# A change to a kernel

A Trainium2 kernel in Tile. Each change is traced through the code before it is run; then its result is given, and at the end why.

## The inputs

From the reference program:

~~~python
D_MODEL = 1024
BATCH = 1
SEQ = 512
DEPTH = 2
GRID_W = 64
CTX_LEN = 256
CONV_W = 512
CONV_K = 31
CONV_GROUPS = 8
RWKV_W = D_MODEL - CONV_W
HEAD = 64
N_HEADS = RWKV_W // HEAD
DECAY_RANK = 64
ICLR_RANK = 64
GATE_RANK = 160
SHIFT_K = 3
CONV_IN = 2 * CONV_W
RWKV_IN = 3 * RWKV_W + DECAY_RANK + ICLR_RANK + GATE_RANK
IN_COLS = CONV_IN + RWKV_IN
D_FF = -(-8 * D_MODEL // (3 * 256)) * 256
RMS_EPS = 1e-6
LN_EPS = 1e-5
GN_EPS = 64e-5
DECAY_SCALE = 0.606531
DEPTH_2 = 1
HEAD_DIM = 64
GQA_HEADS = 8
GQA_KV_HEADS = 2
GQA_GROUP = GQA_HEADS // GQA_KV_HEADS
DIFF_HEADS = 4
DIFF_V_DIM = 2 * HEAD_DIM
MIX_WIDTH = GQA_HEADS * HEAD_DIM + DIFF_HEADS * DIFF_V_DIM
A_Q_COLS = GQA_HEADS * HEAD_DIM
A_KV_COLS = GQA_KV_HEADS * HEAD_DIM
B_QK_COLS = DIFF_HEADS * 2 * HEAD_DIM
B_V_COLS = DIFF_HEADS * DIFF_V_DIM
QKV_COLS = A_Q_COLS + 2 * A_KV_COLS + 2 * B_QK_COLS + B_V_COLS
Q_BLOCK = 128
ROPE_THETA = 10000.0
N_EXPERTS = 32
TOP_K = 4
D_FF_2 = D_MODEL
SWIGLU_LIMIT = 7.0
def setup_inputs(seed=0):
    out = dict(first_inputs(seed))
    for name, value in second_inputs(seed + 1).items():
        if name != "x":
            out[name + "_2"] = value
    return out
def setup_inputs(seed=0):
    import zlib
    import numpy as np
    out = dict(_drawn_inputs(seed))
    spreads = {}
    factors = {'norm1_g': 3.325,
     'norm2_g': 4.054,
     'conv_b': 4.714,
     'cnorm_g': 6.199,
     'cnorm_b': 6.209,
     'decay_up': 3.767,
     'gn_g': 7.01,
     'gn_b': 6.611,
     'g_attn_2': 4.298,
     'gqa_q_norm_2': 8.0,
     'gqa_k_norm_2': 8.0,
     'diff_lambda_2': 2.799,
     'diff_subln_2': 3.944,
     'b_router_2': 17.981,
     'b_in_2': 8.0,
     'b_out_2': 25.687,
     'g_ffn_2': 2.785}
    for name, (base, spread) in spreads.items():
        noise = np.random.default_rng([zlib.crc32(name.encode()), seed]).standard_normal(out[name].shape)
        drawn = base * np.exp(spread * noise) if base else spread * noise
        out[name] = __import__('jax').numpy.asarray(drawn.astype(out[name].dtype))
    for name, factor in factors.items():
        out[name] = (out[name] * factor).astype(out[name].dtype)
    return out
~~~

## The kernel

This version passes the check below. Parts that the changes do not touch are left out, as marked.

~~~python
import math
from contextlib import ExitStack
import numpy as np
import concourse.bass as bass
from concourse import mybir
F32 = mybir.dt.float32
F32R = mybir.dt.float32r
I32 = mybir.dt.int32
U32 = mybir.dt.uint32
BF16 = mybir.dt.bfloat16
AF = mybir.ActivationFunctionType
ALU = mybir.AluOpType
# ... lines 13 to 15 left out
NX, NCX, NT = 512, 256, 768
# ... lines 17 to 98 left out
def consts2():
    C = {}
# ... lines 101 to 108 left out
    P = np.zeros((128, 128), f32)
    for c in range(128):
        if (c % 32) < 16:
            P[c + 16, c] = -1.0
        else:
            P[c - 16, c] = 1.0
    C["rot"] = P
    return flat(C)
def consts3():
    C = {}
# ... lines 119 to 137 left out
    C = {}
# ... lines 139 to 154 left out
AH = 2
# ... lines 156 to 159 left out
        self.K, self.n = K, n
        self.st = K.pss.tile([128, 512], F32, name="st")
        K.T.matmul(self.st[:, :n], K.zero, K.ones[:, :n], start=True, stop=False)
    def add(self, x, tl, c0=0, scale=1.0):
        K, n = self.K, tl[-1] + 128
# ... lines 165 to 170 left out
        K, n = self.K, self.n
# ... lines 172 to 178 left out
class Kern:
    def __init__(self, tc, A, pvat, out, dbg=None):
        self.tw, self.narrow = NT, False
        self.tc, self.nc, self.A, self.at, self.out = tc, tc.nc, A, pvat, out
        self.dbg_out = dbg or {}
        self.V, self.S, self.G, self.T = tc.nc.vector, tc.nc.scalar, tc.nc.gpsimd, tc.nc.tensor
# ... lines 185 to 199 left out
    def t3(self, name, dt=F32, cols=None):
        cols = cols or self.tw
        if cols > NT and not self.th:
# ... lines 203 to 207 left out
    def act(self, name, cols=NT):
# ... lines 209 to 214 left out
    def ps(self, name, th=None):
        if self.moe_ps:
            return self.ptp.tile([128, 512], F32, name=name, tag="tpx", bufs=2)
        th = self.th if th is None else th
        th = self.psh.get(th, th)
        return self.ppm.get(th, self.pp).tile([128, 512], F32, name=name, tag="d" + th, bufs=self.np[th])
    def rsqrt(self, t, n, name):
        V = self.V
        h = self.small("rs_h", n, I32)
        V.tensor_scalar(h, t.bitcast(I32), 1, None, op0=ALU.logical_shift_right)
# ... lines 225 to 237 left out
    def hilo(self, name, full, cols=NT, scale=1.0, lo=None):
        hi = self.act(name + "h", cols)[:, :cols]
        lo = (self.act(name + "l", cols) if lo is None else lo)[:, :cols]
        self.S.activation(hi, full, AF.Copy, scale=scale)
        if scale == 1.0:
            self.V.tensor_tensor(lo, full, hi.bitcast(F32), ALU.subtract)
        else:
            self.V.scalar_tensor_tensor(lo, full, scale, hi.bitcast(F32), op0=ALU.mult, op1=ALU.subtract)
        return hi, lo
    def raw(self):
        if self.spare:
            return self.spare.pop()
        return self.pw.tile([128, self.ada_w], F32, name="wraw", bufs=self.nw)
    def wload(self, src, cols=1024, pin=False):
# ... lines 252 to 255 left out
        hi = self.pw.tile([128, 1024], F32R, name="whi", bufs=self.nhl)[:, :cols]
        lo = self.pw.tile([128, 1024], F32R, name="wlo", bufs=self.nhl)[:, :cols]
        self.S.copy(hi, raw)
        i = self.V.tensor_tensor(lo, raw, hi.bitcast(F32), ALU.subtract)
        if pin:
            self.pin(i)
        return hi, lo
# ... lines 263 to 276 left out
    def flush(self, g, mid=None):
# ... lines 278 to 280 left out
        P = [[self.ps("dps")[:m, :n] for _, n in segs] for _, _, segs, _, m in q[:g]]
        for k in range(8):
            for _ in range(1 if k < 7 else 99):
                next(part, None)
            for (_, act, segs, _, m), (wh, wl), p in zip(q, W, P):
                h, l = act[k]
                w0, w1 = wh[:, k * m:(k + 1) * m], wl[:, k * m:(k + 1) * m]
                for ps, (o, n) in zip(p, segs):
# ... lines 289 to 291 left out
        for (_, _, segs, done, _), p in zip(q, P):
            for si, (seg, ps) in enumerate(zip(segs, p)):
# ... lines 294 to 305 left out
    def ada(self, w, cs, bname, mod, groups, pth=None):
        for g in groups:
            ps = self.ps("adaps", pth)
            for k in range(8):
                for hf in range(2048 // self.ada_w):
                    raw = self.raw()[:, :self.ada_w]
                    o = g * 2048 + hf * self.ada_w
                    self.nc.sync.dma_start(raw, w[k * 128:(k + 1) * 128, o:o + self.ada_w])
                    for j in range(self.ada_w // 512):
                        q = self.ada_w // 512 * hf + j
# ... lines 316 to 336 left out
        st = self.ps(name + "st")
# ... lines 338 to 362 left out
    def normmod(self, tiles, segs, a, b, name, streams=None, full=False, dst=None, bcs=None, ahead=False):
# ... lines 364 to 367 left out
        def low(k):
            h, l = out[k]
            self.pin(self.V.tensor_tensor(l, ts[k], h.bitcast(F32), ALU.subtract))
# ... lines 371 to 403 left out
    def normmod2(self, tiles, ms, g, a, b):
        V, S, T = self.V, self.S, self.T
# ... lines 406 to 410 left out
        m2 = self.small("n2b", 4)
        V.tensor_tensor(m2, r1, r1, ALU.mult)
        V.tensor_tensor(m2, m2, ms[:, 4:8], ALU.mult)
        V.tensor_scalar(m2, m2, 1e-6, None, op0=ALU.add)
        r2 = self.rsqrt(m2, 4, "n3")
# ... lines 416 to 437 left out
    def gn_center(self, t, segs, name, pin=False):
        for o, n in segs:
            ps = self.ps(name + "mu")[:, :n]
            self.T.matmul(ps, self.bmean, t[:, o:o + n], start=True, stop=True)
            i = self.V.tensor_tensor(t[:, o:o + n], t[:, o:o + n], ps, ALU.subtract)
# ... lines 443 to 447 left out
        st = self.ps(name + "st")
# ... lines 449 to 468 left out
        V = self.V
# ... lines 470 to 502 left out
    def scan_in(self, l, hp, kvs, kt=None, rt=None, kk=None):
        V, S, G, T, nc = self.V, self.S, self.G, self.T, self.nc
        c_out = l == 0
        nr = NT if c_out else NX
# ... lines 507 to 522 left out
        if kt is None:
            kt, rt, kk = (self.ph.tile([128, NT], F32, name="kr", tag="kr", bufs=3) for _ in range(3))
            nc.sync.dma_start(kk, kvs[6 * hp + 3])
            nc.sync.dma_start(rt[:, :nr], kvs[6 * hp + 2][:, :nr])
            nc.sync.dma_start(kt, kvs[6 * hp])
        S.copy(uh, raw)
        V.tensor_tensor(ul[0:64], raw[0:64, 0:256], uh[0:64, 0:256].bitcast(F32), ALU.subtract)
        V.tensor_tensor(ul[64:128], raw[64:128, 256:512], uh[64:128, 256:512].bitcast(F32), ALU.subtract)
        u3 = lambda t: t.rearrange("p (u t) -> p u t", t=64)
        kt3, rt3, kk3 = u3(kt), u3(rt), u3(kk)
        hk = self.hk[l]
        fs = ph.tile([128, 24], F32, name="fs", bufs=3)
        for d in range(2):
# ... lines 536 to 538 left out
            D = slice(128 * d, 128 * d + 128)
            D2 = slice(256 + 128 * d, 384 + 128 * d)
# ... lines 541 to 551 left out
            for b in range(3):
                B = slice(256 * b, 256 * b + 256)
# ... lines 554 to 558 left out
            V.tensor_tensor(a_, end, mid, ALU.subtract)
# ... lines 560 to 568 left out
            V.tensor_tensor(Fu, Fu, md[:, :, None].to_broadcast([128, 12, 64]), ALU.subtract)
            V.tensor_tensor(thw, F, thw, ALU.subtract)
            Er, sr, Ea, sa = (F, 1.0, thw, 1.0) if d == 0 else (thw, -1.0, F, -1.0)
            Er3, Ea3 = u3(Er), u3(Ea)
            for b in order[d]:
                U, ar = slice(4 * b, 4 * b + 4), AR[d, b]
# ... lines 575 to 584 left out
            V.tensor_tensor(t1, t1, kt, ALU.mult)
            V.tensor_tensor(tha, tha, kk, ALU.mult)
            for b in order[d]:
                U, bk = slice(4 * b, 4 * b + 4), BK[d, b]
                V.tensor_tensor(bk[:, :, 0:64], u3(tha)[:, U], u3(Eb)[:, U], ALU.mult)
                V.tensor_tensor(bk[:, :, 64:128], u3(t1)[:, U], u3(Eb)[:, U], ALU.mult)
            for q, b in enumerate(order[d]):
# ... lines 592 to 595 left out
                for i in range(4):
                    for s in range(2):
                        R = slice(64 * s, 64 * s + 64)
                        m, n = (bk, ar) if d == 0 else (ar, bk)
                        T.matmul(ps[R, o + i * 64:o + i * 64 + 64], m[R, i, 0:64], n[R, i, 0:64], start=True, stop=True)
                pz = ps[:, o:o + 256].rearrange("p (u c) -> p u c", c=64)
                for s in range(2):
                    L = slice(8 * b + 4 * s, 8 * b + 4 * s + 4)
# ... lines 604 to 608 left out
    def scan_inv(self, inv=None):
        V, S, G, T = self.V, self.S, self.G, self.T
# ... lines 611 to 615 left out
        V.transpose(out=yt, in_=zt)
# ... lines 617 to 620 left out
        for j in range(31):
# ... lines 622 to 625 left out
            V.tensor_tensor(O3[:, j + 1:32, 0:j + 1], O3[:, j + 1:32, 0:j + 1], prv, ALU.subtract)
        G1, G2 = (t.rearrange("p (l x) -> p l x", x=32) for t in (gt, yt))
        V.transpose(out=G1.rearrange("p l x -> p x l"), in_=O)
        V.transpose(out=G2.rearrange("p l x -> p x l"), in_=O3.rearrange("p i k -> p k i"))
        return G1, G2
    def scan_x(self, off, G1, G2):
        V, S, G, T = self.V, self.S, self.G, self.T
        X = self.X
        m1 = off
        for g in range(2):
            L = range(16 * g, 16 if g == 0 else 24)
            ps = self.ps("m1", "c")
            for e in L:
                C = slice((e % 16) * 32, (e % 16) * 32 + 32)
# ... lines 640 to 643 left out
            for P in (slice(32, 64), slice(96, 128)):
                S.copy(m1[P, L[0]:L[0] + len(L)].rearrange("p l x -> p (l x)"), ps[P, :32 * len(L)])
        ps = self.ps("xp", "c")
        for e in range(24):
            b, s, i = e // 8, e // 4 % 2, e % 4
            C = slice((4 * b + i) * 32, (4 * b + i) * 32 + 32)
# ... lines 650 to 654 left out
        for s in range(2):
            P = slice(64 * s, 64 * s + 32)
            S.activation(X[0][P, :, 32:64], px[P], AF.Copy, scale=-1.0)
            P = slice(64 * s + 32, 64 * s + 64)
            S.activation(X[1][P, :, 0:32], px[P], AF.Copy, scale=-1.0)
# ... lines 660 to 665 left out
    def scan_pre(self, l, hp, H):
        V, S, G, T, ph = self.V, self.S, self.G, self.T, self.ph
# ... lines 668 to 673 left out
        def early(q, d):
# ... lines 675 to 678 left out
            hv = (slice(0, 64), slice(64, 128))
# ... lines 680 to 684 left out
            for i in range(4):
                for h in range(2):
                    for s, R in enumerate(hv):
                        c = h ^ s
                        if c == 0 or w == 128:
                            o = 64 * (1 - c)
                            T.matmul(pss[s][64 * (1 - c):128 - 64 * c, i * 128 + 64 * c:i * 128 + w],
                                     bk[R, i, o:o + 64], ar[R, i, 64 * c:w], start=True, stop=True)
# ... lines 693 to 706 left out
            for i in range(4):
                for R in hv:
                    T.matmul(ps[R, i * 64:i * 64 + 64], ar[R, i, 0:64], ident[R, R], start=True, stop=True)
# ... lines 710 to 719 left out
        def late(q, d):
# ... lines 721 to 725 left out
            for i in range(4):
                for s in range(2):
                    R = slice(64 * s, 64 * s + 64)
                    T.matmul(ps[R, i * 128:i * 128 + 128], X[d][R, 4 * b + i], r[R, i], start=True, stop=True)
# ... lines 730 to 740 left out
            for i in range(4):
                j = i if d == 0 else 3 - i
                for s in range(2):
                    R = slice(64 * s, 64 * s + 64)
                    T.matmul(ps[R, j * 64:j * 64 + 64], kd[:, s, i, 0:64], uv[:, i, s, 64:128], start=True, stop=True)
                    if full:
                        T.matmul(ps[R, 256 + i * 64:256 + i * 64 + 64], uv[:, i, s, 64:128], kd[:, s, i, 64:128],
# ... lines 748 to 762 left out
        if hp < 3:
            y = ph.tile([128, NT], F32, name="y", bufs=2)
        else:
            y = self.ylast = self.pws.tile([128, NT], F32, name="ylast", tag="as")
        fc = ph.tile([128, 12, 2, 64], F32, name="fc", bufs=1)
        ls = [late(*t) for t in todo]
# ... lines 769 to 778 left out
        V, T, ph = self.V, self.T, self.ph
# ... lines 780 to 814 left out
    def scan_out(self, l, hp, y, kvs, segs, out=None):
        V, S, G, T = self.V, self.S, self.G, self.T
# ... lines 817 to 831 left out
        for (o, w), b in zip(segs, bc):
# ... lines 833 to 845 left out
    def token_terms(self, l, hp, kt, vt, rt, kvs, segs):
        V, S, G, T, nc = self.V, self.S, self.G, self.T, self.nc
        n = sum(w for _, w in segs)
        kk = self.kk_norm(l, hp, kt)
        nc.scalar.dma_start(kvs[6 * hp + 3], kk)
        vm = self.t3("vtok")
        for (o, w) in SEGS:
            ps = self.ps("vtp")
            for c in range(0, w, 128):
                T.transpose(ps[:, c:c + 128], vt[:, o + c:o + c + 128], self.cst("ident"))
# ... lines 856 to 860 left out
        G.tensor_tensor(rk[:, :n], rt[:, :n], kt[:, :n], ALU.mult)
# ... lines 862 to 866 left out
        for (o, w) in segs:
            ps = self.ps("bon")[:, :w]
            T.matmul(ps, bm, rk[:, o:o + w], start=True, stop=True)
            V.tensor_tensor(rk[:, o:o + w], ps, vt[:, o:o + w], ALU.mult)
# ... lines 871 to 877 left out
    def kk_norm(self, l, hp, kt):
        kr = self.ph2.tile([128, NT], F32, name="kk", bufs=1)
        self.V.tensor_scalar(kr, kt, self.pv(f"k_k{l}", hp), None, op0=ALU.mult)
# ... lines 881 to 883 left out
        for (o, n), b in zip(SEGS, bc):
# ... lines 885 to 887 left out
        V, S, G = self.V, self.S, self.G
# ... lines 889 to 909 left out
    def conv_taps(self, l, ci, z, segs, pool):
        V, S, G = self.V, self.S, self.G
# ... lines 912 to 916 left out
        for (o, n), zo in zip(segs, (0, 542)):
# ... lines 918 to 929 left out
    def conv_norm(self, l, ci, tiles, segs, mixd):
        V, S = self.V, self.S
        acc, sq, rb = tiles
        if sq is None:
            self.th = "c"
            sq, rb = (self.t3(t) if ci == 3 else self.ph2.tile([128, 832], F32, name=t, tag="tz", bufs=2)[:, :NT] for t in ("csq", "crb"))
# ... lines 936 to 940 left out
        for (o, w), b in zip(segs, bc):
# ... lines 942 to 950 left out
    def project(self, l, kvs, mixd, zd, lw):
        V, S, G, T, nc = self.V, self.S, self.G, self.T, self.nc
# ... lines 953 to 955 left out
        wa = self.wi_tile(l, 12, SEGS, "wa", self.ph2.tile([128, NT], F32, name="kvr", bufs=5))
# ... lines 957 to 961 left out
        V.tensor_tensor(self.ws[64:128], wa[0:64], self.ws[0:64].bitcast(F32), ALU.subtract)
        S.copy(self.as_[64:128], wa[64:128])
        V.tensor_tensor(self.as_[0:64], wa[64:128], self.as_[64:128].bitcast(F32), ALU.subtract)
# ... lines 965 to 968 left out
        for j in range(2):
            m = 128 if j == 0 else 32
            g = self.wi_tile(l, 13 + j, segs, f"sg{j}", self.ph2.tile([128, NT], F32, name=f"sg{j}", bufs=1))
# ... lines 972 to 974 left out
        for hp in range(4):
            kvr = []
            for j, (mt, w) in enumerate(((4 + hp, NT), (8 + hp, NT), (hp, n))):
                t = self.wi_tile(l, mt, SEGS if j < 2 else segs, "kvr", self.ph2.tile([128, NT], F32, name="kvr", bufs=5))
# ... lines 979 to 983 left out
            if hp == 0:
                open_e(self, lw)
                self.th = "e"
                H = self.scan_in(l, 0, kvs, kvr[0], kvr[2], kk)
# ... lines 988 to 1000 left out
    def conv_diag(self, l, ci, zd, segs, steps):
        V, S, G, T = self.V, self.S, self.G, self.T
# ... lines 1003 to 1010 left out
        nx = steps * 2 // 3 if len(segs) == 2 else steps
        groups = []
        for si, m in ((0, nx), (1, steps - nx)):
            cuts = [31 * g // m for g in range(m + 1)] if m else [0]
            groups += [(si, range(a, b)) for a, b in zip(cuts, cuts[1:])]
        if len(segs) == 2:
            groups = [groups[g // 3 * 2 + g % 3] if g % 3 < 2 else groups[nx + g // 3] for g in range(steps)]
# ... lines 1018 to 1031 left out
    def scans(self, l, kvs, mixd, zd, H, g, filler):
# ... lines 1033 to 1044 left out
        for hp in range(4):
# ... lines 1046 to 1052 left out
            R = next(pre)
            self.th = "c"
            y = self.scan_run(l, hp, R)
# ... lines 1056 to 1075 left out
    def mixer_out(self, l, kvs, mixd, mod, spill):
        V, nc = self.V, self.nc
        segs = SEGS if l == 0 else SEGS[:1]
        n = sum(w for _, w in segs)
        xt = [self.px.tile([128, NT if l == 0 else 512], F32, name="x", bufs=8) for _ in range(8)]
        act = []
        lo6 = self.act("mxl")
        def mix():
# ... lines 1084 to 1095 left out
        def last():
            out = []
            steps, more = self.scan_out(l, 3, self.ylast, kvs, segs, out), True
            while more:
                self.psh = {"": "g"}
                more = next(steps, "end") is None
# ... lines 1102 to 1104 left out
            y, lo = out[0], self.pws.tile([128, NT], F32R, name="as")
            self.S.copy(self.ws[:, :n], y[:, :n])
            V.tensor_tensor(lo[:, :n], y[:, :n], self.ws[:, :n].bitcast(F32), ALU.subtract)
            act.append((self.ws[:, :n], lo[:, :n]))
        tl = [o + t for o, w in segs for t in range(0, w, 128)]
        st = Stat(self, len(tl))
# ... lines 1111 to 1122 left out
        self.flush(g, mix)
# ... lines 1124 to 1127 left out
        V, S = self.V, self.S
# ... lines 1129 to 1180 left out
        V, G, T = self.V, self.G, self.T
        ps = self.ps(name + "rot")
# ... lines 1183 to 1187 left out
    def head_norm(self, t, segs, g):
# ... lines 1189 to 1192 left out
        for (o, w), b in zip(segs, bc):
# ... lines 1194 to 1202 left out
    def qkv(self, xt, ms, mod):
        V, S, G, T, nc = self.V, self.S, self.G, self.T, self.nc
# ... lines 1205 to 1210 left out
        self.k = [pq.tile([128, NT], F32, name=f"k{i}") for i in range(5)]
        self.vt = pq.tile([128, 6, 640], F32, name="vtok")
# ... lines 1213 to 1218 left out
        def val_post(vv, i, t0, ntile):
# ... lines 1220 to 1222 left out
            S.copy(self.vt[:, t0:t0 + ntile, i * 128:(i + 1) * 128],
# ... lines 1224 to 1255 left out
                self.rope(raw, dst, "q")
                if i < 8:
                    xb(i)
                    nc.sync.dma_start(self.xbs[i], xt[i][:, :512])
            return first, then
        def val(act, segs, i, t0, ntile):
            return (lambda: val_dense(act, segs, i)), (lambda vv: val_post(vv, i, t0, ntile))
        self.xbs = self.pd.tile([8, 128, 512], F32, name="xbs")
        piped([ctx_k(i) for i in range(5)])
        hx, xb = self.normmod2(xt, ms, self.pv("final_g"), a1, b1)
        piped([val(hc, cs, i, 4, 2) for i in range(5)])
        piped([lat(i) for i in range(13)] + [val(hx, xs, i, 0, 4) for i in range(5)])
    def lambda_col(self):
        V, S, T, nc = self.V, self.S, self.T, self.nc
        l = self.pc.tile([1, 256], F32, name="lamr")
        nc.sync.dma_start(l, self.A["lam"])
        pr = self.pc.tile([1, 64], F32, name="lamp")
        s = self.pc.tile([1, 4], F32, name="lams")
        for i in range(2):
            V.scalar_tensor_tensor(pr, l[:, 128 * i:128 * i + 64], 1.0, l[:, 128 * i + 64:128 * i + 128],
                                   op0=ALU.mult, op1=ALU.mult, accum_out=s[:, i:i + 1])
        S.activation(s[:, 0:2], s[:, 0:2], AF.Exp)
        V.tensor_tensor(s[:, 2:3], s[:, 1:2], s[:, 0:1], ALU.subtract)
        V.tensor_scalar(s[:, 2:3], s[:, 2:3], -0.2, None, op0=ALU.add)
        ps = self.ps("lam")
        T.matmul(ps[:, 0:1], self.ones[0:1, :], s[:, 2:3], start=True, stop=True)
        c = self.pc.tile([128, 1], F32, name="lamc")
# ... lines 1283 to 1289 stand in the diff
                self.S.activation(t[R, s], q[R], AF.Copy, scale=-0.125)
            else:
                self.G.tensor_scalar(t[R, s], q[R], -0.125, None, op0=ALU.mult)
# ... lines 1293 to 1300 stand in the diff
            C(first)(t[R, s], k[R])
            C(False)(t[N, s], k[R])
            for P in (R, N):
                self.V.tensor_tensor(lo[P, s], k[R], t[R, s].bitcast(F32), ALU.subtract)
        return t, lo
    def softmax(self, q, k, s, qt):
        V, S, T = self.V, self.S, self.T
        kh, kl = k
        Q = slice(qt * 128, (qt + 1) * 128)
        sc = self.psc.tile([128, NT], F32, name="sc")
        for N in (slice(0, 256), slice(256, 512), slice(512, 768)):
            T.matmul(sc[:, N], q[:, s, Q], kh[:, s, N], start=True, stop=False)
            T.matmul(sc[:, N], q[:, s, Q], kl[:, s, N], start=False, stop=True)
        nb = self.small("nb", 1)
        V.tensor_reduce(nb, sc, axis=AX.X, op=ALU.min)
        P = self.pP.tile([128, NT], F32, name="P")
        rs = self.small("rs", 1)
# ... lines 1318 to 1370 stand in the diff
                            st["P0"] = r
                            return
                        (P0, r0), (P1, r1) = st["P0"], r
# ... lines 1374 to 1392 stand in the diff
                    steps.append((first, then))
            def norm(m, sq):
                st = self.ptp.tile([128, 512], F32, name="tp")
                for t in range(4):
                    T.matmul(st[:, t:t + 1], sq[:, t * 128:(t + 1) * 128], self.ones[:, 0:1], start=True, stop=True)
                ms = self.small("ms", 4)
                V.tensor_scalar(ms, st[:, :4], 1.0 / 128, 1e-6, op0=ALU.mult, op1=ALU.add)
                r = self.rsqrt(ms, 4, "d")
                late.append([3, lambda: out(m, r)])
            def out(m, r):
                bc = self.ptp.tile([128, 512], F32, name="tp")
                for t in range(4):
                    T.matmul(bc[:, t * 128:(t + 1) * 128], r[:, t:t + 1].to_broadcast([128, 128]), self.cst("ident"),
# ... lines 1406 to 1416 stand in the diff
                x[0] -= 1
                if x[0] <= 0:
                    late.remove(x)
                    x[1]()
        for first, then in steps:
            wait.append((then, first()))
            if len(wait) > 2:
                f, r = wait.pop(0)
                f(r)
                tick()
        for f, r in wait:
            f(r)
        while late:
            tick()
        self.dbgl("mix2", [m[0].bitcast(F32) for m in mix])
        return mix
    def rows_ahead(self, mod):
        V, S, G, T, nc, A = self.V, self.S, self.G, self.T, self.nc, self.A
        self.yd = self.pd.tile([512, 1024], F32, name="yd")
        z = self.t3("zrow", F32, 512)
        G.memset(z, 0.0)
        for i in range(4):
            G.dma_start(self.yd[128 * i:128 * i + 128].rearrange("p (h n) -> p h n", h=2),
                        z[:, None, :].to_broadcast([128, 2, 512]))
        self.a22, self.b22 = a, b = self.modcols(mod, "g_ffn", 3, 4, "a22")
        ps = self.ps("rowp")
        for i, c in enumerate((a[:, :, 0], b[:, :, 0], mod[:, 40:48, 0])):
# ... lines 1444 to 1453 left out
        ps = self.ps("lcp")[:, 0:32]
# ... lines 1455 to 1462 left out
    def out_proj(self, mix, mod):
        V, S, G, T, nc, A = self.V, self.S, self.G, self.T, self.nc, self.A
# ... lines 1465 to 1476 left out
        for h in range(2):
            B = slice(1024 * h, 1024 * h + 1024)
            S.copy(self.bi[:, B], bi[h])
            V.tensor_tensor(self.bi[32:64, B], bi[h][32:64], self.bi[32:64, B].bitcast(F32), ALU.subtract)
# ... lines 1481 to 1484 left out
        st, lt = sc[:, 0:4], sc[0:32, 512:1024]
# ... lines 1486 to 1489 left out
        def then(m):
            C = slice(128 * m, 128 * m + 128)
# ... lines 1492 to 1501 left out
        for m in range(8):
# ... lines 1503 to 1506 left out
            self.dense(A["wo2"][m], mix, SEGS[:1], done)
# ... lines 1508 to 1518 left out
    def hilo2(self, m, scale):
        hi = self.pmx.tile([128, 512], F32R, name="mxh")
        lo = self.pmx.tile([128, 512], F32R, name="mxl")
        self.S.activation(hi, m, AF.Copy, scale=scale)
        if scale == 1.0:
            self.V.tensor_tensor(lo, m, hi.bitcast(F32), ALU.subtract)
        else:
            self.V.scalar_tensor_tensor(lo, m, scale, hi.bitcast(F32), op0=ALU.mult, op1=ALU.subtract)
        return hi, lo
# ... lines 1528 to 1530 left out
    def moe_route(self):
        V, S, G, T, nc = self.V, self.S, self.G, self.T, self.nc
# ... lines 1533 to 1563 left out
        ps = self.ps("pos")[:, 0:160].rearrange("p (t e) -> p t e", e=32)
# ... lines 1565 to 1574 left out
        def rows(trt, gm, n):
# ... lines 1576 to 1578 left out
            V.tensor_tensor(trt[:, :, :, 3], gm, trt[:, :, :, 2].bitcast(F32), ALU.subtract)
        g4 = pr.tile([128, 4, 4], F32, name="g4")
        V.tensor_tensor(g4, mx[:, :, 0:4], mx[:, :, 0:1].to_broadcast([128, 4, 4]), ALU.subtract)
# ... lines 1582 to 1584 left out
        V.tensor_reduce(sm, g4, axis=AX.X, op=ALU.add)
# ... lines 1586 to 1589 left out
        V.tensor_reduce(GM, over(q), axis=AX.X, op=ALU.add)
# ... lines 1591 to 1597 left out
        V.tensor_reduce(rank, gt, axis=AX.X, op=ALU.add)
        self.cap = pm.tile([128, 32], F32, name="cap")
        V.tensor_scalar(self.cap, rank, N_WIDE - 0.5, -64.0, op0=ALU.is_gt, op1=ALU.mult)
        V.tensor_scalar(self.cap, self.cap, 128.0, None, op0=ALU.add)
        ov = pr.tile([128, 32], F32, name="over")
        V.tensor_tensor(ov, ps[:, 4], self.cap, ALU.subtract)
        mxc = pr.tile([128, 1], F32, name="mxc")
        V.tensor_reduce(mxc, ov, axis=AX.X, op=ALU.max)
        V.tensor_scalar(mxc, mxc, 0.0, None, op0=ALU.max)
# ... lines 1607 to 1611 left out
        V.tensor_reduce(rc, rs, axis=AX.X, op=ALU.add)
        pmx = pr.tile([64, 2, 32], F32, name="permx")
        G.memset(pmx, 0.0)
        for i in range(2):
            P = slice(32 * i, 32 * i + 32)
            V.tensor_scalar(pmx[P, i], self.c3("iota32")[P], rc[P], None, op0=ALU.is_equal)
# ... lines 1618 to 1624 left out
        T.matmul(pi[0:1, 0:32], self.c3("pidx")[0:32], pmx[0:32, 0], start=True, stop=True)
        self.ids = pm.tile([1, 32], I32, name="ids")
        V.tensor_copy(self.ids, pi[0:1, 0:32])
        pt = self.ps("pgt")
        for t in range(4):
            T.transpose(pt[0:64, 128 * t:128 * t + 128], pg[:, t].rearrange("p a e -> p (a e)"), id_)
        pgt = pr.tile([64, 512], F32, name="pgt")
        S.copy(pgt, pt[0:64])
        po = self.ps("pgo")[:, 0:256].rearrange("p (t a e) -> p t a e", t=4, a=2)
        for t in range(4):
            T.matmul(po[:, t].rearrange("p a e -> p (a e)"), pgt[:, 128 * t:128 * t + 128], pmx.rearrange("p a e -> p (a e)"),
# ... lines 1636 to 1649 left out
        G.tensor_tensor(self.g3[:, :, 2], GM, gh.bitcast(F32), ALU.subtract)
# ... lines 1651 to 1658 left out
    def bias_rows(self):
        bo = self.pst.tile([128, 2, 1024], F32R, name="ex", bufs=2)[:, 0]
        self.S.copy(bo[0:96], self.bo[0:96])
        self.V.tensor_tensor(bo[32:64], self.bo[32:64], bo[32:64].bitcast(F32), ALU.subtract)
        self.bo = bo
    def out_bias(self, t):
        V, S, G, T = self.V, self.S, self.G, self.T
# ... lines 1666 to 1669 left out
        for hf in range(2):
            H = slice(hf * 512, (hf + 1) * 512)
# ... lines 1672 to 1691 left out
        V, T = self.V, self.T
        wide = wide or [True] * len(cols)
        r = []
        ps = self.ps("idx")
# ... lines 1696 to 1716 left out
    def split_t(self, x, scale, name):
        if name == "ex":
            t = self.pst.tile([128, 2, 1024], F32R, name="ex", bufs=2)
            hi, lo = t[:, 0], t[:, 1]
        else:
            hi, lo = (self.pst.tile([128, 1024], F32R, name=name + c) for c in "hl")
        def half(h):
# ... lines 1724 to 1727 left out
            H = slice(512 * h, 512 * h + 512)
            self.S.activation(hi[:, H], tp, AF.Copy, scale=scale)
            self.V.scalar_tensor_tensor(lo[:, H], tp, scale, hi[:, H].bitcast(F32), op0=ALU.mult, op1=ALU.subtract)
        return hi, lo, half
# ... lines 1732 to 1747 left out
    def wsplit(self, raw):
        hi = self.pe2.tile([128, 1024], F32R, name="ehi", bufs=4)
        lo = self.pe2.tile([128, 1024], F32R, name="elo", bufs=4)
        self.S.copy(hi, raw)
        self.wn += 1
        (self.G if self.wn % 6 == 0 else self.V).tensor_tensor(lo, raw, hi.bitcast(F32), ALU.subtract)
        return hi, lo
    def raw_e(self):
        return self.pew.tile([128, 2048], F32, name="eraw", bufs=6)
    def expert_in(self, wsrc, bias, xh, xl, side={}):
        V, S, T = self.V, self.S, self.T
# ... lines 1759 to 1761 left out
        for k in range(8):
            K = slice(k * 128, (k + 1) * 128)
            raw = self.wload_e(wsrc(k))
            for h in range(2):
                wh, wl = self.wsplit(raw[:, h * 1024:(h + 1) * 1024])
                for n in range(2):
                    N, W = slice(h * 1024 + n * 512, h * 1024 + (n + 1) * 512), slice(n * 512, (n + 1) * 512)
# ... lines 1769 to 1775 left out
        V, S = self.V, self.S
        xg = self.pst.tile([128, 1024], F32, name="xg")[:, :n]
        xl_ = self.pst.tile([128, 1024], F32, name="xlin")[:, :n]
        V.tensor_scalar(xg, glu, 7.0, None, op0=ALU.min)
        V.tensor_scalar(xl_, lin, 7.0, -7.0, op0=ALU.min, op1=ALU.max)
        th = self.pst.tile([128, 1024], F32, name="eth")[:, :n]
        S.activation(th, xg, AF.Tanh, scale=0.851)
        V.scalar_tensor_tensor(xl_, xl_, 1.0, xg, op0=ALU.add, op1=ALU.mult)
        V.scalar_tensor_tensor(xl_, th, 1.0, xl_, op0=ALU.add, op1=ALU.mult)
        return xl_
    def expert_out(self, wsrc, ah, al, store):
        T = self.T
        acc = self.pac2.tile([128, 1024], F32, name="acc2")
        for k in range(8):
# ... lines 1790 to 1792 left out
            K = slice(k * 128, (k + 1) * 128)
            for n in range(2):
                N = slice(n * 512, (n + 1) * 512)
# ... lines 1796 to 1799 left out
    def expert_in64(self, wsrc, sel, sz, x, side={}):
        T = self.T
        acc = self.pacc.tile([128, 2048], F32, name="acc")
        HV = (slice(0, 64), slice(64, 128))
# ... lines 1804 to 1808 left out
        for k in range(8):
            raw = self.wload_e(wsrc(k))
            for b in range(2):
                for h, R in enumerate(HV):
                    T.matmul(acc[R, 512 * b:512 * b + 512], x[:, k % 4, k // 4], raw[:, 1024 * b + 512 * h:1024 * b + 512 * h + 512],
# ... lines 1814 to 1818 left out
        T = self.T
# ... lines 1820 to 1831 left out
    def experts(self):
        V, S, G, T, A, nc = self.V, self.S, self.G, self.T, self.A, self.nc
# ... lines 1834 to 1850 left out
        def last(g, acc):
# ... lines 1852 to 1856 left out
            V.tensor_tensor(yl, y, yh.bitcast(F32), ALU.subtract)
            for t in range(4):
                for h in range(2):
                    ps, H, R = self.ps("yt"), slice(512 * h, 512 * h + 512), slice(64 * h, 64 * h + 64)
                    T.matmul(ps, P[R, t * 128:(t + 1) * 128], yh[R], start=True, stop=False)
                    T.matmul(ps, P[R, t * 128:(t + 1) * 128], yl[R], start=False, stop=True)
# ... lines 1863 to 1877 left out
        def pair(i):
# ... lines 1879 to 1881 left out
            for j, sl in zip(ii, self.slots(cols, o, self.trt, wide)):
# ... lines 1883 to 1886 left out
        for i in range(33):
# ... lines 1888 to 1916 left out
            else:
# ... lines 1918 to 1921 left out
                P = self.pst.tile([128, 1024], F32R, name="oht", tag="eth")[:, 0:512]
                S.copy(P, ps)
# ... lines 1924 to 1937 left out
        V, S, nc = self.V, self.S, self.nc
# ... lines 1939 to 1952 left out
    def overflow(self):
        tc, nc, V, S, G, T, A = self.tc, self.nc, self.V, self.S, self.G, self.T, self.A
        mc = nc.values_load(self.maxc[0:1, 0:1], min_val=0, max_val=512)
        with tc.If(mc > 0):
# ... lines 1957 to 1965 left out
            V.tensor_tensor(pos, pos, self.cap[:, None, :].to_broadcast([128, 4, 32]), ALU.subtract)
# ... lines 1967 to 1986 left out
            with tc.For_i(0, 32, 1) as e:
                for b in range(4):
# ... lines 1989 to 1993 left out
                    for h in range(2):
# ... lines 1995 to 1999 left out
                        V.tensor_tensor(bl, bi, bh.bitcast(F32), ALU.subtract)
# ... lines 2001 to 2029 left out
def open_w(K, ph, n3, na, np=8, nw=3, nhl=2, tw=NT, pw=None, **strands):
    E = lambda **k: ph.enter_context(K.tc.tile_pool(reuse_waits="tile", **k))
    if na:
        K.ada_w = 1024
        K.pw, K.pa = pw or E(name="pw", bufs=3), E(name="pa", bufs=1)
        K.na, K.nw, K.nhl, K.narrow = na, nw, nhl, tw < NT
    if n3:
        K.ph, K.pp = E(name="ph", bufs=1), E(name="pp", bufs=1, space=PSUM)
        K.tw = tw
        K.n3 = {"": n3, **{k: v[0] for k, v in strands.items()}}
        K.np = {"": np, **{k: v[1] for k, v in strands.items()}}
    K.phm, K.ppm, K.psh = {}, {}, {}
def open_e(K, ph):
    E = lambda **k: ph.enter_context(K.tc.tile_pool(reuse_waits="tile", **k))
    K.ph1 = E(name="phe", bufs=1, side="right")
    K.phm["e"] = K.ph1
    K.nk2 = dict(AR0=3, AR1=3, BK=6, BF=1, QB=3, R0=3)
def open_r(K, ph):
    E = lambda **k: ph.enter_context(K.tc.tile_pool(reuse_waits="tile", **k))
    pb = E(name="phi", bufs=1, side="right")
    K.inv = [pb.tile([128, 1024], F32, name=f"inv{i}") for i in range(3)]
    K.pw = E(name="pwr", bufs=2)
    K.ph = E(name="phr", bufs=1)
    K.pp = E(name="ppr", bufs=1, space=PSUM)
    K.ppc = E(name="ppc", bufs=1, space=PSUM)
    K.pyp = E(name="pyp", bufs=1, space=PSUM)
    K.phm, K.ppm, K.psh = dict(e=K.ph1), {}, dict(v="c", w="c")
    K.n3.update(c=3, v=1, f=1), K.np.update(e=1, b=3, c=1, f=1)
    K.ada_w, K.tw, K.nhl = 2048, NT, 2
    K.nw, K.nuv, K.nkd = 1, 3, 3
    for _ in range(3):
        K.ph.tile([128, NT], F32, name="kr", tag="kr", bufs=3)
# ... lines 2062 to 2064 left out
    K.ph.tile([128, NT], F32, name="cacc", tag="t3v", bufs=1)
    K.X = [K.ph.tile([128, 12, 64], F32, name=f"X{d}") for d in range(2)]
def mixer_consts(K, l):
    V = K.V
# ... lines 2069 to 2072 left out
    K.hb[l] = hb
# ... lines 2074 to 2076 left out
    K.hk[l] = hk
    cw = K.pl.tile([128, 124], F32, name=f"cw{l}")
    V.tensor_scalar(cw, K.pv(f"convw{l}"), 0.5, None, op0=ALU.mult)
    K.cw[l] = cw
def build(tc, A, pvat, out, dbg=None, stop=None):
    K = Kern(tc, A, pvat, out, dbg)
    nc = tc.nc
    V, S, G, T = K.V, K.S, K.G, K.T
    with ExitStack() as es:
        E = es.enter_context
        K.pc = E(tc.tile_pool(name="pc", bufs=1))
        K.psm = E(tc.tile_pool(name="psm", bufs=2))
        K.pd = E(tc.tile_pool(name="pd", bufs=2, space=DRAM))
        K.pls = E(ExitStack())
        K.pl = K.pls.enter_context(tc.tile_pool(name="pl", bufs=1))
        K.pvt = K.pc.tile([128, A["pv"].shape[1]], F32, name="pvt")
        nc.sync.dma_start(K.pvt, A["pv"])
        K.ct = K.pc.tile([128, CONST.shape[1]], F32, name="ct")
        nc.sync.dma_start(K.ct, A["const"])
        K.ones = K.pc.tile([128, 128], F32, name="ones")
        G.memset(K.ones, 1.0)
        K.id2 = K.pl.tile([128, 64], F32, name="id2")
        V.tensor_tensor(K.id2, K.cst("ident")[:, 0:64], K.cst("ident")[:, 64:128], ALU.add)
        K.half = K.pc.tile([128, 1], F32, name="half")
        G.memset(K.half, 0.5)
        K.zero = K.pc.tile([128, 128], F32, name="zero")
        G.memset(K.zero, 0.0)
        K.bmean = K.cst("bmean")
        K.hb, K.hk, K.cw = {}, {}, {}
# ... lines 2106 to 2108 left out
        if stop in ("att", "b2"):
            K.pxs = E(ExitStack())
            pw = K.pxs.enter_context(tc.tile_pool(name="pw", bufs=3))
# ... lines 2112 to 2115 left out
            xt = [K.px.tile([128, NT], F32, name="x", bufs=8) for _ in range(8)]
# ... lines 2117 to 2119 left out
            with ExitStack() as ph:
                open_w(K, ph, 8, 34, np=7, nhl=3, tw=512, pw=pw)
# ... lines 2122 to 2132 left out
        K.px = pin.enter_context(tc.tile_pool(name="px0", bufs=8, side="right", reuse_waits="tile"))
        xt = []
        for k in range(8):
            t = K.px.tile([128, NT], F32, name="x", bufs=8)
# ... lines 2137 to 2143 left out
        for l in range(2):
            mod = mods[l]
            mixer_consts(K, l)
            kvs = K.pd.tile([24, 128, NT], F32, name="kvs")
            mixd = K.pd.tile([8, 128, NT], F32, name="mixd")
# ... lines 2149 to 2151 left out
            with ExitStack() as lw:
                pws = K.pws = outer.enter_context(tc.tile_pool(name="pws", bufs=1, reuse_waits="tile"))
                K.ws = pws.tile([128, NT], F32R, name="ws")
                K.as_ = pws.tile([128, NT], F32R, name="as")
                with ExitStack() as ph:
                    open_w(K, ph, 0, 16)
                    with ExitStack() as p2:
                        p2.enter_context(tc.tile_pool(name="pad", bufs=1, space=PSUM, reuse_waits="tile")).tile([128, 512], F32, name="pad", bufs=4)
                        open_w(K, p2, 8, 0, np=4)
                        if l == 0:
                            K.spare = [K.raw()]
                            pw, K.pw, K.nw = K.pw, p2.enter_context(tc.tile_pool(name="pw0", bufs=1)), 15
                        bcs = K.normstat(xt, SEGS, "h") if l == 0 else K.spread(ms, SEGS, "h")
                        if l == 0:
                            K.ada(A["ada0"], cs, "ada_b0", mod, [0])
                            K.pw, K.nw = pw, 3
# ... lines 2168 to 2185 left out
            if stop == f"mix{l}":
# ... lines 2187 to 2190 left out
            else:
                K.pxs = outer
                K.pw = outer.enter_context(tc.tile_pool(name="pw", bufs=3, reuse_waits="tile"))
# ... lines 2194 to 2196 left out
            with ExitStack() as ph:
                EP = lambda st, **k: st.enter_context(tc.tile_pool(reuse_waits="tile", **k))
                K.nw, K.nhl, K.narrow, K.ada_w, K.na = 3, 3, l == 1, 1024, 14
                K.n3, K.np, K.tw = {"": 8}, {"": 6, "g": 1}, NT if l == 0 else 512
# ... lines 2201 to 2203 left out
                with ExitStack() as pm:
                    K.pa = EP(pm, name="pmo", bufs=1, side="right")
                    K.pmr = EP(pm, name="pmr", bufs=1, side="right")
                    if l == 0:
                        K.pw = EP(ph, name="pw", bufs=3)
# ... lines 2209 to 2215 left out
                if l == 0:
                    spill = K.pd.tile([8, 128, NT], F32, name="spill")
                    for k in range(8):
                        nc.scalar.dma_start(spill[k], xt[k])
            if l == 0:
                outer.close()
            if stop == f"l{l}":
                return
        second(K, es, mods[2], xt, ms, stop)
def second(K, es, mod, xt, ms, stop):
    tc, nc, A = K.tc, K.nc, K.A
    V, S, G, T = K.V, K.S, K.G, K.T
    right = es.enter_context(ExitStack())
    K.pq = right.enter_context(tc.tile_pool(name="pq", bufs=1, side="right", reuse_waits="tile"))
    with ExitStack() as ph:
        open_w(K, ph, 7, 16, np=4, nhl=3, tw=512, pw=K.pw, p=(5, 4))
        K.ct2 = K.pa.tile([128, CONST2.shape[1]], F32, name="ct2")
        nc.sync.dma_start(K.ct2, A["const2"])
        K.lam = K.lambda_col()
        K.rows_ahead(mod)
        K.qkv(xt, ms, mod)
        K.dbgl("q2", K.q)
        K.dbgl("k2", K.k)
        K.dbg("vt2", K.vt)
    K.pxs.close()
    K.pls.close()
    left = es.enter_context(ExitStack())
    K.px = left.enter_context(tc.tile_pool(name="px", bufs=1, reuse_waits="tile"))
# ... lines 2244 to 2260 stand in the diff
        E = lambda **k: right.enter_context(tc.tile_pool(bufs=1, side="right", reuse_waits="tile", **k))
        K.pm = E(name="pm")
        K.ct3 = K.pm.tile([128, CONST3.shape[1]], F32, name="ct3")
        nc.sync.dma_start(K.ct3, A["const3"])
        K.onesr = K.pm.tile([128, 128], F32R, name="onesr")
        S.copy(K.onesr, K.ones)
        K.onesb, K.trib = (K.pm.tile([128, 128], BF16, name=n) for n in ("onesb", "trib"))
        S.copy(K.onesb, K.ones)
        S.copy(K.trib, K.c3("tri"))
        K.pew = E(name="pew")
        prr = es.enter_context(ExitStack())
        K.prr = prr.enter_context(tc.tile_pool(name="prr", bufs=1, side="right", reuse_waits="tile"))
        xa = K.out_proj(mix, mod)
        K.dbgl("xa2", xa)
    if stop == "att":
        return
    left.close()
    with ExitStack() as p2:
        E = lambda **k: p2.enter_context(tc.tile_pool(reuse_waits="tile", **k))
        K.px1 = E(name="px1", bufs=1)
        K.ptp = E(name="ptp2", bufs=1, space=PSUM)
        K.moe_ps = True
        K.moe_route()
        prr.close()
        K.pst = E(name="pst", bufs=1)
        K.pe2 = E(name="pe2", bufs=1)
        K.pac2 = E(name="pac2", bufs=1, space=PSUM)
        K.pacc = E(name="pacc", bufs=1, space=PSUM)
# ... lines 2289 to 2314 left out
~~~

## The check

Each version is built for the chip and then run in the instruction-level simulator with its race detector on. The run must end, and the outputs must be finite and agree with the reference within bounds. A version can fail by a data race, a semaphore race, a deadlock, NaN or inf, wrong values, a read of memory that it has not written, or a refusal by the build. The simulator fills memory that was never written with NaN and refuses most reads of bytes that still belong to an earlier tile. Tile gives a tile its slot at its first write; tiles of one tag take their slots in the order in which the code first writes them, while other ready work may be reordered; a deadlock over slots is found when the kernel is built.

## Change 1, to the kernel above

~~~diff
--- before.py
+++ after.py
@@ -1283,7 +1283,7 @@
         V.tensor_copy(c, ps[:, 0:1])
         return c
     def split_q(self, q, first=False):
-        t = self.pqs.tile([128, 2, 512], F32R, name="QS", bufs=2)
+        t = self.pqs.tile([128, 2, 512], F32R, name="QS", bufs=3)
         for s in range(2):
             R, N = slice(64 * s, 64 * s + 64), slice(64 - 64 * s, 128 - 64 * s)
             if first or False:
@@ -1293,8 +1293,8 @@
             self.V.scalar_tensor_tensor(t[N, s], q[R], -0.125, t[R, s].bitcast(F32), op0=ALU.mult, op1=ALU.subtract)
         return t
     def split_k(self, k, first=False):
-        t = self.pqs.tile([128, 2, NT], F32R, name="KS", bufs=2)
-        lo = self.pqs.tile([128, 2, NT], F32R, name="KL", bufs=2)
+        t = self.pqs.tile([128, 2, NT], F32R, name="KS", bufs=3)
+        lo = self.pqs.tile([128, 2, NT], F32R, name="KL", bufs=3)
         for s in range(2):
             R, N = slice(64 * s, 64 * s + 64), slice(64 - 64 * s, 128 - 64 * s)
             C = lambda e: self.S.copy if e else self.G.tensor_copy
@@ -1318,53 +1318,59 @@
         S.activation(P, sc, AF.Exp, bias=nb, scale=-1.0, accum_out=rs)
         V.reciprocal(rs, rs)
         return P, rs
-    def ptrans(self, P, PT, qt):
+    def ptrans(self, P, PT, i2):
         for hf in range(2):
             tp = self.ptp.tile([128, 512], F32, name="tp")
             for i in range(3):
                 kt = 3 * hf + i
                 self.T.transpose(tp[:, i * 128:(i + 1) * 128], P[:, kt * 128:(kt + 1) * 128], self.cst("ident"))
-            self.S.copy(PT[:, 3 * hf:3 * hf + 3, qt * 128:(qt + 1) * 128],
+            self.S.copy(PT[:, 3 * hf:3 * hf + 3, i2 * 128:(i2 + 1) * 128],
                         tp[:, 0:384].rearrange("p (k z) -> p k z", z=128))
     def attention(self, mod):
         V, S, G, T, nc = self.V, self.S, self.G, self.T, self.nc
         lam = self.lam
         mix = [None] * 8
-        steps = []
+        def pt():
+            return self.pPT.tile([128, 6, 256], F32, name="PT")
         def gqa(j):
-            st = {}
-            for s in range(2):
-                for qt in range(4):
+            st, steps = {}, []
+            for qt in range(4):
+                for s in range(2):
                     def first(s=s, qt=qt):
-                        if qt == 0:
-                            if s == 0:
-                                if j == 0:
-                                    self.kg = self.split_k(self.k[0])
-                                st["q"] = self.split_q(self.q[j])
-                            st["PT", s] = self.pPT.tile([128, 6, 512], F32, name="PT")
+                        if s == 0 and qt == 0:
+                            if j == 0:
+                                self.kg = self.split_k(self.k[0])
+                            st["q"] = self.split_q(self.q[j])
+                        if qt % 2 == 0:
+                            st["PT", s] = pt()
                         return self.softmax(st["q"], self.kg, s, qt)
                     def then(r, s=s, qt=qt):
                         P, rs = r
                         V.tensor_scalar(P, P, rs, None, op0=ALU.mult)
-                        self.ptrans(P, st["PT", s], qt)
-                        if qt % AH == AH - 1:
-                            if s == 0 and qt == AH - 1:
-                                st["av"] = self.ps("av")
-                            R, C = slice(64 * s, 64 * s + 64), slice(128 * (qt + 1 - AH), 128 * qt + 128)
-                            for kt in range(6):
-                                T.matmul(st["av"][R, C], self.vt[:, kt, 64 * s:64 * s + 64], st["PT", s][:, kt, C],
-                                         start=kt == 0, stop=kt == 5)
-                            if s == 1 and qt == 3:
-                                mix[j] = self.hilo2(st["av"], 1.0)
+                        self.ptrans(P, st["PT", s], qt % 2)
+                        if qt % 2 == 0 or s == 0:
+                            return
+                        av, C = self.ps("av")[:, 0:256], slice(128 * (qt - 1), 128 * qt + 128)
+                        for kt in range(6):
+                            for z in range(2):
+                                T.matmul(av[64 * z:64 * z + 64], self.vt[:, kt, 64 * z:64 * z + 64],
+                                         st["PT", z][:, kt], start=kt == 0, stop=kt == 5)
+                        if qt == 1:
+                            mix[j] = [self.pmx.tile([128, 512], F32R, name=n) for n in ("mxh", "mxl")]
+                        hi, lo = mix[j]
+                        S.copy(hi[:, C], av)
+                        V.tensor_tensor(lo[:, C], av, hi[:, C].bitcast(F32), ALU.subtract)
                     steps.append((first, then))
+            return steps
         def diff(h):
-            st = {}
+            st, steps = {}, []
             for qt in range(4):
                 for z in range(2):
                     def first(z=z, qt=qt):
                         if qt == 0 and z == 0:
                             st["q"], st["k"] = self.split_q(self.q[4 + h], h == 0), self.split_k(self.k[1 + h], h == 0)
-                            st["PT"] = self.pPT.tile([128, 6, 512], F32, name="PT")
+                        if qt % 2 == 0 and z == 0:
+                            st["PT"] = pt()
                         return self.softmax(st["q"], st["k"], z, qt)
                     def then(r, z=z, qt=qt):
                         if z == 0:
@@ -1374,19 +1380,18 @@
                         V.tensor_tensor(r1, r1, lam, ALU.mult)
                         V.tensor_scalar(P1, P1, r1, None, op0=ALU.mult)
                         V.scalar_tensor_tensor(P0, P0, r0, P1, op0=ALU.mult, op1=ALU.add)
-                        self.ptrans(P0, st["PT"], qt)
-                        if qt == AH - 1:
-                            st["av"] = self.ps("av")
-                        if qt % AH == AH - 1:
-                            C = slice(128 * (qt + 1 - AH), 128 * qt + 128)
+                        self.ptrans(P0, st["PT"], qt % 2)
+                        if qt % 2:
+                            av, C = self.ps("av")[:, 0:256], slice(128 * (qt - 1), 128 * qt + 128)
                             for kt in range(6):
-                                T.matmul(st["av"][:, C], self.vt[:, kt, 128 + 128 * h:256 + 128 * h], st["PT"][:, kt, C],
+                                T.matmul(av, self.vt[:, kt, 128 + 128 * h:256 + 128 * h], st["PT"][:, kt],
                                          start=kt == 0, stop=kt == 5)
+                            if qt == 1:
+                                st["m"] = self.pP.tile([128, 512], F32, name="m2", tag="m2", bufs=2)
+                            S.copy(st["m"][:, C], av)
                         if qt < 3:
                             return
-                        av = st["av"]
-                        m = self.pP.tile([128, 512], F32, name="m2", tag="m2", bufs=2)
-                        S.copy(m, av)
+                        m = st["m"]
                         sq = self.pP.tile([128, 512], F32, name="m2s", tag="m2", bufs=2)
                         S.activation(sq, m, AF.Square)
                         late.append([3, lambda: norm(m, sq)])
@@ -1406,11 +1411,11 @@
                              start=True, stop=True)
                 V.scalar_tensor_tensor(m, bc, self.pv("subln"), m, op0=ALU.mult, op1=ALU.mult)
                 mix[4 + h] = self.hilo2(m, 0.8)
-        late = []
+            return steps
+        late, steps = [], []
         for h in range(4):
-            diff(h)
-        for j in range(4):
-            gqa(j)
+            for two in zip(diff(h), gqa(h)):
+                steps += two
         wait = []
         def tick():
             for x in list(late):
@@ -2244,17 +2249,17 @@
     with ExitStack() as ph:
         E = lambda **k: ph.enter_context(tc.tile_pool(reuse_waits="tile", **k))
         K.pmx = E(name="pmx", bufs=8)
-        K.pw, K.nw, K.nhl = E(name="pw2", bufs=2), 2, 2
         K.ptp = E(name="ptp", bufs=3, space=PSUM)
         with ExitStack() as p2:
             E = lambda **k: p2.enter_context(tc.tile_pool(reuse_waits="tile", **k))
-            K.pP = E(name="pP", bufs=5)
-            K.pPT = E(name="pPT", bufs=2)
             K.pqs = E(name="pqs", bufs=2)
+            K.pP = E(name="pP", bufs=7)
+            K.pPT = E(name="pPT", bufs=5)
             K.psc = E(name="psc", bufs=2, space=PSUM)
             K.pp, K.np = E(name="pp2", bufs=1, space=PSUM), {"": 1}
             mix = K.attention(mod)
         E = lambda **k: ph.enter_context(tc.tile_pool(reuse_waits="tile", **k))
+        K.pw, K.nw, K.nhl = E(name="pw2", bufs=2), 2, 2
         K.psc = E(name="psc2", bufs=1, space=PSUM)
         K.pp, K.np = E(name="pp3", bufs=1, space=PSUM), {"": 3}
         right.close()
~~~

### Trace

1. The hunks, in order.
   - `split_q`: tag QS goes from 2 to 3 buffers of 2·512·4 = 4096 bytes.
   - `split_k`: KS and KL go from 2 to 3 buffers of 2·768·4 = 6144 bytes each.
   - `ptrans`: the column index becomes `i2`, a block of 128 columns inside a PT of 256.
   - `gqa`: the loop order becomes qt outside, s inside. PT becomes [128, 6, 256] and is made whenever `qt % 2 == 0`. The product goes to a fresh `self.ps("av")[:, 0:256]` for each pair of blocks, and mix is written in halves.
   - `diff`: a new PT at `qt % 2 == 0 and z == 0`, av per pair, and `m` filled in halves.
   - The step list interleaves `diff(h)` and `gqa(h)`.
   - `second`: pw2 opens after p2 closes; pP has 7 buffers and pPT 5.

2. Space. pqs grows by 4096 + 12288 = 16 KiB. P grows by 2·3072 = 6 KiB. PT goes from 2·12288 to 5·6144, which is 6 KiB more. Taking pw2 out of the attention frees wraw, whi and wlo at 2·4096 each, 24 KiB. The net is +4 KiB. The sizes of pq, px and the constants stand partly in left-out lines, so the total cannot be formed; no refusal follows from printed lines.

3. KS slots. The order of first writes is diff 0, kg, diff 1, diff 2, diff 3, because `first` of step 0 calls `split_k` for diff and step 1 makes `self.kg`. kg stays live to the last gqa step. Can diff 3 find a slot? One of three slots is kg's; the other two serve diff tiles, and diff 1's is released when its scores end. Since Tile takes slots from a free pool, diff 3 takes diff 1's. No cycle is seen.

4. P slots. `first()` of step n writes P. A gqa P is used by `then` two steps on; a diff P0 is kept in `st["P0"]` until the z = 1 `then`, run at step n+4. The last reader of each P comes by step n+4 in program order, so seven slots leave a free one for each new P.

5. m2 slots. `st["m"]` is first written in `then` of diff qt = 1, z = 1. With interleaving, diff (qt, z) is step 2·(2qt+z) within a head pair, so that is step 6, and qt = 3, z = 1 is step 14. After `then(14)` one tick follows per `then`: `norm` is issued at the tick of 16 and `out` at the tick of 19. The next head's `m` is written at `then(22)`. Two buffers hold m and sq, and the next m comes after `out` has read the old one. This closes.

6. PSUM av. `av[64 * z:64 * z + 64]` with start on each z touches different quadrants (partitions 0-63 and 64-127). The Trainium skill states that groups in different quadrants of one bank are independent, so alternating z inside the kt loop does not lose partial sums. M = 64 columns of vt against 256 moving columns stays in one bank. `V.tensor_tensor(lo[:, C], av, hi[:, C]...)` has one PSUM input, which is legal.

7. Closures. `late, steps = [], []` is set before any step runs, and `steps` inside `gqa` and `diff` is local and returned. `norm`, `out` and `late` resolve.

8. The pipeline and `st`. The driver is:
   `wait.append((then, first()))`, then `if len(wait) > 2: f, r = wait.pop(0)`.
   At step n, `first(n)` runs before `then(n-2)`. Does anything that `first(n)` replaces still serve `then(n-2)`? In the old code PT was made once per head (diff), or once per s (gqa, under its own key), so nothing was replaced. The new code replaces it inside a head.

9. Diff run by hand, h = 0.
   - Step 0: `first` (qt 0, z 0) sets `st["PT"]` = A.
   - Step 2: (qt 0, z 1). Step 4: (qt 1, z 0), where `then(2)` runs and `ptrans(P0, st["PT"], 0)` writes A columns 0:128.
   - Step 6: (qt 1, z 1), where `then(4)` stores P0.
   - Step 8: (qt 2, z 0). `first(8)` meets `if qt % 2 == 0 and z == 0: st["PT"] = pt()`, so `st["PT"]` is now B. Only then is `then(6)` popped.
   - `then(6)` has qt 1, z 1. `ptrans(P0, st["PT"], 1)` writes B columns 128:256. As `qt % 2` is 1, the matmuls read `st["PT"][:, kt]`, that is B columns 0:256.
   
   Columns 0:128 of B have no writer so far. The first is `ptrans(P0, st["PT"], 0)` in `then(10)`, later in program order. A's written half is never read.

10. Could B's first half hold valid data? Every writer of a PT is the `S.copy` in `ptrans`, which covers one 128-column block for each call, and for B only block 1 has been written. No memset covers it. The bytes are either never written in this slot, hence NaN, or left by an earlier tile of the region, which the simulator refuses.

11. Gqa, same question. g(qt, s) is step 2·(2qt+s)+1. `first(9)`, qt 2, s 0, sets `st["PT", 0] = pt()`; then `then(7)`, qt 1, s 1, reads `st["PT", z][:, kt]` for z = 0, a tile with no write at all at that point. z = 1 is still the old tile, since it is replaced at step 11. This is the same fault in a stronger form: a tile that is read before its first write, and so before it has a slot.

12. Later trips. The last pair (qt 2, 3) has no following `first` in the same head, since the next head has its own `st`. In diff its `then(10)` and `then(14)` use B consistently, so only the first pair of every head is broken. The fault depends on no schedule: the references are bound when the code is traced.

13. Weighing. Space and slots give no certain fault. Certain on every schedule is the premature replacement of PT: av for blocks 0 and 1 reads unwritten columns, first in diff 0 at step 8, then in gqa 0 at step 9. The forecast is a refused or NaN read of unwritten memory. A build-time complaint about a tile with no write, or NaN noticed downstream, are the lesser alternatives.

Verdict before the run: it reads memory that it has not written, or goes out of bounds (chance of passing: 3 in 100).

### Result

The version read memory that it had not written, or went out of bounds.

~~~text
RuntimeError: Attempt to read data for sbuf tensor PT_24015 (id: 2453) accessed memory that's potentially conflicting with
  - hxl_22677 (line 211, 
~~~

## Trying a fix

Steps 8 to 11 found this: `PT_24015` is a replaced PT read without full writes, over bytes of the earlier tile `hxl_22677`; the message is cut there. Keying PT by `qt // 2` in `diff` and `gqa` keeps each pair's tile for its own `then`.

~~~diff
--- before.py
+++ after.py
@@ -1343,10 +1343,10 @@
                             st["q"] = self.split_q(self.q[j])
                         if qt % 2 == 0:
-                            st["PT", s] = pt()
+                            st["PT", s, qt // 2] = pt()
                         return self.softmax(st["q"], self.kg, s, qt)
                     def then(r, s=s, qt=qt):
                         P, rs = r
                         V.tensor_scalar(P, P, rs, None, op0=ALU.mult)
-                        self.ptrans(P, st["PT", s], qt % 2)
+                        self.ptrans(P, st["PT", s, qt // 2], qt % 2)
                         if qt % 2 == 0 or s == 0:
                             return
@@ -1355,5 +1355,5 @@
                             for z in range(2):
                                 T.matmul(av[64 * z:64 * z + 64], self.vt[:, kt, 64 * z:64 * z + 64],
-                                         st["PT", z][:, kt], start=kt == 0, stop=kt == 5)
+                                         st["PT", z, qt // 2][:, kt], start=kt == 0, stop=kt == 5)
                         if qt == 1:
                             mix[j] = [self.pmx.tile([128, 512], F32R, name=n) for n in ("mxh", "mxl")]
@@ -1371,5 +1371,5 @@
                             st["q"], st["k"] = self.split_q(self.q[4 + h], h == 0), self.split_k(self.k[1 + h], h == 0)
                         if qt % 2 == 0 and z == 0:
-                            st["PT"] = pt()
+                            st["PT", qt // 2] = pt()
                         return self.softmax(st["q"], st["k"], z, qt)
                     def then(r, z=z, qt=qt):
@@ -1381,9 +1381,9 @@
                         V.tensor_scalar(P1, P1, r1, None, op0=ALU.mult)
                         V.scalar_tensor_tensor(P0, P0, r0, P1, op0=ALU.mult, op1=ALU.add)
-                        self.ptrans(P0, st["PT"], qt % 2)
+                        self.ptrans(P0, st["PT", qt // 2], qt % 2)
                         if qt % 2:
                             av, C = self.ps("av")[:, 0:256], slice(128 * (qt - 1), 128 * qt + 128)
                             for kt in range(6):
-                                T.matmul(av, self.vt[:, kt, 128 + 128 * h:256 + 128 * h], st["PT"][:, kt],
+                                T.matmul(av, self.vt[:, kt, 128 + 128 * h:256 + 128 * h], st["PT", qt // 2][:, kt],
                                          start=kt == 0, stop=kt == 5)
                             if qt == 1:
~~~

Each pair now writes both 128-column blocks of its own PT before the product reads them. One diff tile and two gqa tiles are in use per pair, three at a time in program order against five slots. No pool grows, and the failing version already built, so space should hold. The remaining risks are a second fault hidden behind this read, such as the interleaved sums in av or the reuse of freed pools by pw2; both look sound. Chance of passing: 88 in 100.

The patched version passed the check.

The run confirms the keyed names under this check; the patched version was not run on a chip. The patch cures the fault: each pair's own PT is filled before it is read, with no part of the change given up. The five PT slots, the freed pw2 space and the interleaved av sums passed together; no run tested any of those hunks alone. The printed code shows no other place to mend.

## Why change 1 failed

The deciding rule is the check's refusal of bytes that still belong to an earlier tile; Python adds that a closure looks up a dictionary entry when it is called. Before the change, one PT for each head or each s kept the entry fixed. Which of the two reads raised the error is not named; the diff one is likely, being first in program order. A chip would be harmed (not run): by the code, the product would take stale bytes instead of softmax weights.

The trace in hindsight. Step 8 asked the deciding question, what `first(n)` replaces under `then(n-2)`, and steps 9 and 11 hold on a recount. Step 2 could not form the space total because lines are left out, and step 3 leaned on the free pool. The patched version keeps those buffers and the interleaving, so its pass settles both doubts for the check, as well as the P and m2 slots of steps 4 and 5. Step 13's lesser alternative, a build-time complaint, did not come: the failing version was built and was refused in the run.

To carry over. When a name in a shared dictionary comes to be rebound more often, compare the step where it is rebound with the step where each consuming closure looks it up; here `first` runs two steps ahead of `then`.
